# A change to a kernel

A Trainium2 kernel in raw Bass for eight cores. Each change is traced through the code before it is run; then its result is given, and at the end why.

## The inputs

From the reference program:

~~~python
D_MODEL = 1024
BATCH = 1
SEQ = 1024
DEPTH = 1
DN_HEADS = 8
DN_HEAD_DIM = 128
DN_WIDTH = DN_HEADS * DN_HEAD_DIM
CONV_K = 4
CHUNK = 64
S5_WIDTH = D_MODEL // 2
S5_GROUP = 16
S5_GROUPS = S5_WIDTH // S5_GROUP
S5_STATE = 64
EPS = 1e-6
IN_COLS = 4 * DN_WIDTH + 2 * DN_HEADS + 2 * S5_WIDTH + 2 * D_MODEL
kernel_name = 'hybrid_deltanet_s5_adaln_block'
_drawn_inputs = setup_inputs
def setup_inputs(seed: int = 0) -> dict:
    key = jax.random.key(seed)
    ks = jax.random.split(key, 24)
    nrm = jax.random.normal
    L_, D_ = DEPTH, D_MODEL
    dt_dn = jnp.exp(jax.random.uniform(ks[4], (L_, DN_HEADS), minval=np.log(1e-3), maxval=np.log(1e-1)))
    lam_re = -0.5 + 0.01 * nrm(ks[8], (L_, S5_GROUPS, S5_STATE))
    lam_im = jnp.broadcast_to(np.pi * jnp.arange(S5_STATE, dtype=jnp.float32), (L_, S5_GROUPS, S5_STATE))
    return {
        'x': nrm(ks[0], (BATCH, SEQ, D_)),
        'c': nrm(ks[1], (BATCH, D_)),
        'w_ada': nrm(ks[2], (L_, D_, 3 * D_)) * (0.5 * D_ ** -0.5),
        'b_ada': 0.01 * nrm(ks[3], (L_, 3 * D_)),
        'w_in': nrm(ks[5], (L_, D_, IN_COLS)) * D_ ** -0.5,
        'dn_conv_w': nrm(ks[6], (L_, CONV_K, 3 * DN_WIDTH)) * CONV_K ** -0.5,
        'dn_a_log': jnp.log(jax.random.uniform(ks[7], (L_, DN_HEADS), minval=1.0, maxval=16.0)),
        'dn_dt_bias': dt_dn + jnp.log(-jnp.expm1(-dt_dn)),
        'dn_norm_w': 1.0 + 0.02 * nrm(ks[9], (L_, DN_HEAD_DIM)),
        'w_proj_a': nrm(ks[10], (L_, DN_WIDTH, D_)) * DN_WIDTH ** -0.5,
        's5_lambda_re': lam_re,
        's5_lambda_im': lam_im,
        's5_log_dt': jax.random.uniform(ks[11], (L_, S5_GROUPS), minval=np.log(1e-3), maxval=np.log(1e-1)),
        's5_b_re': nrm(ks[12], (L_, S5_GROUPS, S5_STATE, S5_GROUP)) * (2 * S5_GROUP) ** -0.5,
        's5_b_im': nrm(ks[13], (L_, S5_GROUPS, S5_STATE, S5_GROUP)) * (2 * S5_GROUP) ** -0.5,
        's5_c_re': nrm(ks[14], (L_, S5_GROUPS, S5_GROUP, S5_STATE)) * S5_STATE ** -0.5,
        's5_c_im': nrm(ks[15], (L_, S5_GROUPS, S5_GROUP, S5_STATE)) * S5_STATE ** -0.5,
        's5_d': nrm(ks[16], (L_, S5_WIDTH)),
        's5_glu_w': nrm(ks[17], (L_, S5_WIDTH, S5_WIDTH)) * S5_WIDTH ** -0.5,
        's5_glu_b': 0.01 * nrm(ks[18], (L_, S5_WIDTH)),
        'w_proj_b': nrm(ks[19], (L_, S5_WIDTH, D_)) * S5_WIDTH ** -0.5,
        'w_out': nrm(ks[20], (L_, D_, D_)) * D_ ** -0.5,
        'final_norm_w': 1.0 + 0.02 * nrm(ks[21], (D_,)),
    }
def setup_inputs(seed=0):
    import zlib
    import numpy as np
    out = dict(_drawn_inputs(seed))
    spreads = {}
    factors = {'b_ada': 8.0,
     'dn_norm_w': 22.071,
     's5_lambda_re': 64.0,
     's5_lambda_im': 43.816,
     's5_log_dt': 54.088,
     's5_b_re': 54.088,
     's5_b_im': 62.424,
     's5_c_re': 54.032,
     's5_c_im': 60.472,
     's5_glu_b': 64.0,
     'final_norm_w': 7.864,
     's5_glu_w': 3.725}
    for name, (base, spread) in spreads.items():
        noise = np.random.default_rng([zlib.crc32(name.encode()), seed]).standard_normal(out[name].shape)
        drawn = base * np.exp(spread * noise) if base else spread * noise
        out[name] = __import__('jax').numpy.asarray(drawn.astype(out[name].dtype))
    for name, factor in factors.items():
        out[name] = (out[name] * factor).astype(out[name].dtype)
    return out
~~~

## The kernel

This version passes the check below. Parts that the changes do not touch are left out, as marked.

~~~python
from contextlib import ExitStack
import concourse.bass as bass
from concourse import mybir
CORES = 8
P = 128
D = 1024
T = 1024
OWN = T // CORES
HEADS, HD = 8, 128
KT = D // P
NT = T // P
HALF = T // 2
CONV_K = 4
QW = OWN + CONV_K
S5W, GROUPS, GI, PS = 512, 32, 16, 64
CT = S5W // P
CG = P // GI
STEP = 8
NCH = T // STEP
OC = OWN // STEP
NB = NT - 1
EPS = 1e-6
CW = 512
SUB = 16
# ... lines 25 to 34 left out
TILE_U, TILE_ZB, TILE_GLU, TILE_PB = 0, 4, 8, 10
# ... lines 36 to 54 left out
RX, RA = 3, 2
# ... lines 56 to 62 left out
SPLIT = [n for n in range(TILE_U, TILE_ZB)] + sorted(tile_of_head(t, s) for t in range(HEADS) for s in "qkv")
# ... lines 64 to 68 left out
def build_program(nc, a, out, y_dram, g_dram):
    ctx = ExitStack()
    with ctx:
# ... lines 72 to 74 left out
            return ctx.enter_context(nc.semaphore(name))
        sb = sb_in(ctx)
        cst = sb("cst", [P, NCONST, P])
        raw = sb("raw", [P, RW, D])
# ... lines 79 to 84 stand in the diff
        ident = cst[:, IDENT, :]
        w_landed = [sem(f"w_landed{n}") for n in range(RL)]
        w_hi, w_lo, w_lo_dve, w_used = sem("w_hi"), sem("w_lo"), sem("w_lo_dve"), sem("w_used")
# ... lines 88 to 99 left out
        def wait_read(eng, t):
            if t in SPLIT:
                wait_lo(eng, t)
            else:
                eng.wait_ge(w_used, t + 1)
# ... lines 105 to 114 left out
        def split_hi(act, t):
            wait_landed(act, t)
            n = SPLIT.index(t)
            if n >= RS:
                act.wait_ge(w_used, SPLIT[n - RS] + 1)
            act.activation(w_parts(t)[0], raw_of(t), ACT.Copy).then_inc(w_hi, 1)
        def split_lo(eng, t):
            eng.wait_ge(w_hi, SPLIT.index(t) + 1)
            hi, lo = w_parts(t)
            ins = eng.tensor_tensor(lo, raw_of(t), hi.bitcast(F32), ALU.subtract)
            ins.then_inc(w_lo_dve if t in LO_ON_DVE else w_lo, 1)
# ... lines 126 to 143 left out
        LR, LI, DTT, TH, LDT, NN, SN, SH, CC, MAG, T_A, T_B, DEN = range(13)
        Q = lambda n: q[:, n, :]
        s5_in, par, par_act, bb_done = sem("s5_in"), sem("par"), sem("par_act"), sem("bb_done")
# ... lines 147 to 151 left out
        def s5_sines(act):
            act.wait_ge(par, PAR_ANGLE)
            act.activation(Q(MAG), Q(LDT), ACT.Exp).then_inc(par_act, 1)
            act.activation(Q(SN), Q(TH), ACT.Sin).then_inc(par_act, 1)
            act.activation(Q(SH), Q(TH), ACT.Sin, scale=0.5).then_inc(par_act, 1)
        def s5_magnitudes(act):
            for k in range(OC):
                act.activation(mgk[:, k, :], Q(LDT), ACT.Exp, scale=float(STEP * k)).then_inc(par_act, 1)
            for k in range(NB):
                act.activation(mgk2[:, k, :], Q(LDT), ACT.Exp, scale=float(OWN * k)).then_inc(par_act, 1)
        def s5_params_pool(pool, bscr):
# ... lines 163 to 169 left out
            def link(ins):
                n[0] += 1
                ins.then_inc(bb_done, 1)
                pool.wait_ge(bb_done, n[0])
# ... lines 174 to 182 left out
        def s5_links(dve, n):
            def link(ins):
                n[0] += 1
                ins.then_inc(par, 1)
# ... lines 187 to 205 left out
        def s5_factor(dve, link, n, are, aim):
            tt = dve.tensor_tensor
            dve.wait_ge(par_act, 4)
            link(tt(Q(T_A), Q(SH), Q(SH), ALU.mult))
            link(dve.tensor_scalar(Q(CC), Q(T_A), -2.0, 1.0, ALU.mult, ALU.add))
            link(tt(are[:, 1, :], Q(MAG), Q(CC), ALU.mult))
            link(tt(aim[:, 1, :], Q(MAG), Q(SN), ALU.mult))
            link(dve.memset(are[:, 0, :], 1.0))
            link(dve.memset(aim[:, 0, :], 0.0))
            link(tt(Q(T_A), Q(LR), Q(LR), ALU.mult))
            link(tt(Q(T_B), Q(LI), Q(LI), ALU.mult))
            link(tt(Q(DEN), Q(T_A), Q(T_B), ALU.add))
            link(dve.reciprocal(Q(DEN), Q(DEN)))
            link(dve.tensor_scalar(Q(NN), are[:, 1, :], 1.0, None, ALU.subtract))
            link(tt(Q(T_A), Q(NN), Q(LR), ALU.mult))
            link(tt(Q(T_B), aim[:, 1, :], Q(LI), ALU.mult))
            link(tt(Q(T_A), Q(T_A), Q(T_B), ALU.add))
            link(tt(Q(T_A), Q(T_A), Q(DEN), ALU.mult))
            link(tt(Q(T_B), aim[:, 1, :], Q(LR), ALU.mult))
            link(tt(Q(TH), Q(NN), Q(LI), ALU.mult))
# ... lines 226 to 238 stand in the diff
                bi = aim[:, m:m + 1, :].to_broadcast([P, m, GROUPS])
                x0, x1 = pw[:, 0, 0:m, :], pw[:, 1, 0:m, :]
                link(tt(x0, sr, br, ALU.mult))
                link(tt(x1, si, bi, ALU.mult))
                link(tt(are[:, m + 1:2 * m + 1, :], x0, x1, ALU.subtract))
                link(tt(x0, sr, bi, ALU.mult))
                link(tt(x1, si, br, ALU.mult))
                link(tt(aim[:, m + 1:2 * m + 1, :], x0, x1, ALU.add))
            lo_, hi_ = slice(0, PS), slice(PS, P)
            for dst, rows, src, sgn in ((ua, lo_, are, 1.0), (ua, hi_, aim, 1.0), (va, lo_, aim, -1.0), (va, hi_, are, 1.0),
                                        (ca, lo_, are, 1.0), (ca, hi_, aim, -1.0), (cb, lo_, aim, -1.0), (cb, hi_, are, -1.0)):
                m = dst.shape[1]
                link(dve.tensor_scalar(dst[rows, :, :], src[rows, 0:m, :], sgn, None, ALU.mult))
# ... lines 252 to 258 stand in the diff
            bada = s1("bada", [P, 2 * KT])
            modT = s1("modT", [P, 2 * KT])
            mask = s1("mask", [P, NT])
            ss = s1("ss", [P, NT])
            rstd = s1("rstd", [P, NT])
            mhalf = s1("mhalf", [P, 1])
            x_in = [sem(f"x_in{n}") for n in range(RX)]
# ... lines 266 to 270 left out
            x_t, xT_done = sem("x_t"), sem("xT_done")
# ... lines 272 to 274 left out
            def h_lo(eng, k):
                eng.wait_ge(hH_done, k + 1)
                ins = eng.tensor_tensor(hL[:, k, :], xT[:, k, :], hH[:, k, :].bitcast(F32), ALU.subtract)
                ins.then_inc(hL_pool if k in HL_POOL else hL_dve, 1)
            p1 = s1("p1", [P, GROUPS, STEP + 1, GI])
# ... lines 280 to 282 left out
            tab2 = s1("tab2", [P, 2, GROUPS, STEP])
            dta = s1("dta", [P, 3, HEADS])
            baH = s1("baH", [P, KT, 2 * HEADS], F32R)
            baL = s1("baL", [P, KT, 2 * HEADS], F32R)
            xT_place = xT[:, :, :].rearrange("p k t -> p (k t)")
            un = xT_place[:, 0:P * GROUPS].rearrange("p (g j i) -> p g j i", j=STEP, i=GI)
# ... lines 289 to 297 stand in the diff
            bscr = early[:, 2 * P * STEP:3 * P * STEP].rearrange("p (a g i) -> p a g i", a=2, i=GI)
            rot = q[:, 0:4, :]
            dtb, alog, ea = (dta[:, n, :] for n in range(3))
            ct2, st2 = (tab2[:, n, :, :] for n in range(2))
            PcPs = tab2[:, :, :, :].rearrange("p a g c -> p (a g c)")[:, 0:2 * GROUPS * NB].rearrange("p (a g b) -> p a g b", a=2, b=NB)
            baW = mg0[:, :, :].rearrange("p g c -> p (g c)")[:, 0:KT * 2 * HEADS].rearrange("p (k c) -> p k c", k=KT)
            spots = areR[:, :, :].rearrange("p g c -> p (g c)")
# ... lines 305 to 308 left out
            dg = un[:, :, :, :].rearrange("p g j i -> p g (j i)")
            XO = mgk[:, :, :].rearrange("p k g -> p (k g)")[:, 0:GROUPS * (OC - 1)].rearrange("p (g c) -> p g c", g=GROUPS)
            yo = [t[0:OC, :, :, :].rearrange("c a g i -> c (a g i)").rearrange("c (j g i) -> c j g i", j=STEP, g=CG) for t in (s5b, s5c)]
            flat = lambda t: t.rearrange("p g c -> p (g c)")
            half2 = lambda t: (flat(t[:, :, :])[:, n * 512:(n + 1) * 512].rearrange("p (g c) -> p g c", g=GROUPS) for n in range(2))
# ... lines 314 to 320 stand in the diff
            names = ("s5tab", "s5_rev", "un_done", "ug_full", "ug_done", "w_ready", "wT_full", "w1_done", "X_full",
                     "own_done", "pre_done", "J_full", "state", "p_done", "K_full", "ksb_done", "ksb_d", "dg_zero", "y_full",
                     "yo_done", "ba_in", "baH_done", "baL_done", "ba_full", "ba_copied", "J_copied", "ba_t", "ba_nat", "col_act", "col_dve", "col_pe")
            (s5tab, s5_rev, un_done, ug_full, ug_done, w_ready, wT_full, w1_done, X_full, own_done, pre_done, J_full, state,
             p_done, K_full, ksb_done, ksb_d, dg_zero, y_full, yo_done, ba_in, baH_done, baL_done, ba_full, ba_copied, J_copied, ba_t, ba_nat,
# ... lines 326 to 332 left out
            v4 = lambda t: t[:, :, :].rearrange("p g (k i) -> p g k i", i=GI)
            wt2 = s5c[:, :, :, :].rearrange("p a g i -> p (a g i)").rearrange("p (g c) -> p g c", g=CG)
            Bb = lambda c, i: s5b[:, c, g8(i), :].unsqueeze(2).to_broadcast([P, CG, STEP, GI])
            Av = lambda t, i: t[:, :, g8(i)].rearrange("p k g -> p g k").unsqueeze(3).to_broadcast([P, CG, STEP, GI])
# ... lines 337 to 343 stand in the diff
                step(eng.tensor_tensor(p1[:, g8(i), :, :], C(0, STEP + 1), A(ca, STEP + 1), ALU.mult))
                step(eng.tensor_tensor(pt, C(1, STEP), A(cb, STEP), ALU.mult))
                eng.tensor_tensor(p1[:, g8(i), 0:STEP, :], p1[:, g8(i), 0:STEP, :], pt, ALU.add)
                step(eng.tensor_tensor(s5c[:, 1, g8(i), :], s5c[:, 1, g8(i), :], cb[:, STEP, g8(i)].unsqueeze(2).to_broadcast([P, CG, GI]), ALU.mult))
                step(eng.tensor_tensor(p1[:, g8(i), STEP, :], p1[:, g8(i), STEP, :], s5c[:, 1, g8(i), :], ALU.add))
            with nc.Block() as block:
                @block.sync
                def _(sp):
# ... lines 352 to 358 left out
                    for n in range(2):
                        sp.dma_start(xr[:, n, :], a["x"][n]).then_inc(x_in[n], 16)
                    sp.dma_start(cst[:, :, :], a["cst"]).then_inc(k_in, 16)
                    sp.dma_start(xr[:, 2, :], a["x"][2]).then_inc(x_in[2], 16)
# ... lines 363 to 366 left out
                        load_ada(f)
                    sp.dma_start(mask[:, :], a["mask"]).then_inc(mask_in, 16)
                    for f in range(2, 4):
# ... lines 370 to 376 stand in the diff
                    for t in range(RW, TILE_LATE):
                        load_w(sp, t)
                    for i in range(CT):
# ... lines 380 to 382 left out
                        for jr in range(STEP):
                            sp.dma_start(dg[jr * GI:(jr + 1) * GI, g8(i), (STEP - 1 - jr) * GI:P],
                                         taps_at[i % NK][0:GI, :, 0:(jr + 1) * GI]).then_inc(dg_in[i % NK], 16)
                    for n in range(NK):
                        sp.wait_ge(dg_in[n], 16 * STEP * CT // NK)
                    load_w(sp, TILE_LATE)
                    for i in range(CT):
                        sp.wait_ge(yo_done, 2 * i + 2)
                        sp.dma_start(y_dram.rearrange("(c j) x -> c j x", j=STEP)[:, :, i * P:(i + 1) * P],
                                     yo[i % NY].rearrange("c j g i -> c j (g i)")).then_inc(y_stored[i % NY], 16)
                    for n in range(NY):
                        sp.wait_ge(y_stored[n], 16 * CT // NY)
                    sp.wait_ge(g_stored, 16)
                @block.scalar
                def _(act):
                    act.dma_start(cT[:, :], a["cT"]).then_inc(small_in, 16)
                    act.dma_start(bada[:, :], a["bada"]).then_inc(small_in, 16)
                    def evict_x(n):
                        act.wait_ge(x_t, n + 1)
                        if n + RX < NT:
                            act.dma_start(xr[:, n % RX, :], a["x"][n + RX]).then_inc(x_in[n % RX], 16)
                        act.activation(xT[:, :, n * P:(n + 1) * P], ps[:, 2 * (n % 2):2 * (n % 2) + 2, :].rearrange("p a (k t) -> p (a k) t", k=4),
                                       ACT.Copy).then_inc(xT_done, 1)
                    for n in range(NT):
                        act.wait_ge(x_in[n % RX], 16 * (n // RX + 1))
                        if n:
                            act.wait_ge(sq_done, n)
                        act.activation(ps[:, 6:8, :].rearrange("p a b -> p (a b)"), xr[:, n % RX, :], ACT.Square, accum_out=ss[:, n:n + 1]).then_inc(sq_done, 1)
                        if n >= 1:
# ... lines 412 to 419 stand in the diff
                        act.wait_ge(mod_done, 5 * (half + 1))
                        for k in range(k0, k0 + KT // 2 + 1):
                            if k < k0 + KT // 2:
# ... lines 423 to 426 left out
                    act.wait_ge(xT_done, NT)
                    scaled_and_split(0)
                    split_hi(act, 0)
# ... lines 430 to 444 stand in the diff
                        act.wait_ge(wT_full, i + 1)
                        if i >= 1:
                            act.wait_ge(X_full, i)
                        for n in range(2):
# ... lines 449 to 455 stand in the diff
                            act.activation(taps_at[i % NK][0:GI, 4 * n:4 * n + 4, :], ps[0:GI, 6 + n, :].rearrange("p (g c) -> p g c", g=4), ACT.Copy).then_inc(ksb_done, 1)
                    act.wait_ge(ba_full, 1)
                    act.activation(baT, ps[0:2 * HEADS, 4:6, :].rearrange("p a b -> p (a b)"), ACT.Copy).then_inc(ba_copied, 1)
                    act.wait_ge(J_full, 1)
                    act.activation(rr[:, :, 1:OC], ps[:, 1, 0:GROUPS * (OC - 1)].rearrange("p (g c) -> p g c", g=GROUPS), ACT.Copy).then_inc(J_copied, 1)
# ... lines 461 to 466 left out
                    for i in range(CT):
# ... lines 468 to 470 left out
                        for n in range(2):
                            act.activation(yo[i % NY][:, :, 4 * n:4 * n + 4, :].rearrange("c j g i -> c g j i"),
                                           ps[0:OC, 4 + 2 * (i % 2) + n, :].rearrange("c (g j i) -> c g j i", g=4, j=STEP), ACT.Copy).then_inc(yo_done, 1)
# ... lines 474 to 480 left out
                def _(pool):
# ... lines 482 to 494 left out
                    def step(ins):
                        m[0] += 1
                        ins.then_inc(p_done, 1)
                        pool.wait_ge(p_done, m[0])
                    pool.wait_ge(par, PAR_DONE)
# ... lines 500 to 506 stand in the diff
                    pool.memset(mg0[:, :, 0:1], 0.0).then_inc(s5_rev, 1)
                    pool.wait_ge(par_act, PAR_ACT)
                    pool.tensor_copy(mg0[:, :, 1:OC], mgk[:, 1, :].unsqueeze(2).to_broadcast([P, GROUPS, OC - 1])).then_inc(s5_rev, 1)
                    pool.wait_ge(ug_full, 8)
                    pool.memset(dg[:, :, :], 0.0).then_inc(dg_zero, 1)
                    for i in range(1, CT):
                        if i == 1:
                            pool.wait_ge(s5tab, NDVE)
# ... lines 515 to 521 stand in the diff
                    pool.wait_ge(wT_full, CT)
                    pool.tensor_tensor(d1[:, :, 1:OC], XO, ct[:, :, 1:OC], ALU.mult).then_inc(s5_rev, 1)
                    pool.wait_ge(J_copied, 1)
                    pool.tensor_tensor(rr[:, :, 1:OC], rr[:, :, 1:OC], st_[:, :, 1:OC], ALU.mult).then_inc(s5_rev, 1)
                    pool.wait_ge(s5_rev, 4)
                    pool.tensor_tensor(d1[:, :, 1:OC], d1[:, :, 1:OC], rr[:, :, 1:OC], ALU.add).then_inc(s5_rev, 1)
                @block.tensor
                def _(pe):
                    def transpose_x(n):
# ... lines 531 to 533 left out
                        for k in range(KT):
                            tr = pe.transpose(ps[:, 2 * (n % 2) + k // 4, k % 4 * P:(k % 4 + 1) * P], xr[:, n % RX, k * P:(k + 1) * P], ident)
                        tr.then_inc(x_t, 1)
# ... lines 537 to 557 left out
                    for t in range(TILE_U, TILE_ZB):
                        wait_lo(pe, t)
                        for kk in range(2):
                            k = 2 * (t - TILE_U) + kk
                            pe.wait_ge(hL_pool if k in HL_POOL else hL_dve, len([n for n in range(k + 1) if (n in HL_POOL) == (k in HL_POOL)]))
                            for jr in range(STEP):
                                mm = product3(pe, ps[:, jr, :], hH[:, k, STEP - 1 - jr::STEP], hL[:, k, STEP - 1 - jr::STEP],
                                              *(w[:, kk * CW:(kk + 1) * CW] for w in w_parts(t)), k == 0, k == KT - 1)
                        mm.then_inc(w_used, 1)
                    pe.wait_ge(un_done, STEP)
                    for b in range(8):
                        for n in range(4):
                            tr = pe.transpose(ps[:, b, n * P:(n + 1) * P], un[:, 4 * b + n, :, :].rearrange("p j i -> p (j i)"), ident)
                        tr.then_inc(ug_full, 1)
# ... lines 572 to 591 stand in the diff
                            mm = pe.matmul(ps[0:GI, 6 + n // 4, n % 4 * P:(n % 4 + 1) * P], bbst[:, gr, :],
                                           p1[:, gr, 0:STEP, :].rearrange("p k i -> p (k i)"), start=True, stop=True)
                        mm.then_inc(K_full, 1)
                    def chunk_states(i):
# ... lines 596 to 598 left out
                        for n in range(CG):
                            mm = pe.matmul(ps[:, 2 + n // 4, n % 4 * P:(n % 4 + 1) * P], w1[:, n, :], ug[:, i * CG + n, :], start=True, stop=True)
                        mm.then_inc(X_full, 1)
                    def decay_and_beta(i):
                        if i == 0:
                            pe.wait_ge(baL_done, 1)
                        for k in range(i * KT // CT, (i + 1) * KT // CT):
# ... lines 606 to 615 left out
                    pe.wait_ge(own_done, CT)
                    pe.matmul(ps[:, 1, 0:GROUPS * (OC - 1)], cst[:, JSWAP, :], flat(XO), start=True, stop=True).then_inc(J_full, 1)
                    pe.wait_ge(pre_done, 4 * CT)
# ... lines 619 to 636 left out
                    for n in range(NK):
                        pe.wait_ge(dg_in[n], 16 * STEP * CT // NK)
                    pe.wait_ge(ksb_done, 2 * CT)
# ... lines 640 to 642 left out
                    pe.matmul(ps[:, 3, :], cst[:, JSWAP, :], flat(t2), start=True, stop=True).then_inc(J_full, 1)
# ... lines 644 to 656 left out
                def _(dve):
                    def normalise(n):
                        dve.wait_ge(sq_done, n + 1)
                        dve.tensor_scalar(ss[:, n:n + 1], ss[:, n:n + 1], 1.0 / D, EPS, ALU.mult, ALU.add).then_inc(ms_done, 1)
                        dve.wait_ge(rstd_done, n + 2)
                        dve.tensor_scalar(xr[:, n % RX, :], xr[:, n % RX, :], rstd[:, n:n + 1], None, ALU.mult).then_inc(xn_done, 1)
                    def column_block(f):
                        m, half = ADA[f]
                        dve.wait_ge(ada_used, 2 * f + 2)
                        dve.tensor_tensor(pick[:, :, :], ps[:, 4 + f % 2, :].rearrange("p (q d) -> p q d", q=4),
                                          cst[:, IDENT:IDENT + 1, :].to_broadcast([P, 4, P]), ALU.mult).then_inc(ada_out, 1)
# ... lines 668 to 673 left out
                    dve.tensor_copy(cB[:, :, :], cT[:, :].unsqueeze(2).to_broadcast([P, KT, P])).then_inc(cB_done, 1)
                    def one_plus_scale(half, n):
                        dve.wait_ge(mod_done, n - 1)
                        sc = modT[:, KT + 4 * half:KT + 4 * half + 4]
# ... lines 678 to 696 stand in the diff
                        xk = xT[:, k, :].rearrange("p (n t) -> p n t", n=NT)
                        dve.scalar_tensor_tensor(xk, mask[:, :].unsqueeze(2).to_broadcast([P, NT, P]), modT[:, k:k + 1], xk, ALU.mult, ALU.add).then_inc(hf_done, 1)
                    for k in range(KT // 2):
                        shifted(k)
                        if k:
# ... lines 702 to 707 stand in the diff
                        shifted(k)
# ... lines 709 to 745 stand in the diff
                        tt(v4(dgw), Bb(0, i), Av(ua, i), ALU.mult).then_inc(w_ready, 1)
                        if i == 0:
                            tt(v4(tmp), Bb(1, i), Av(va, i), ALU.mult).then_inc(w_ready, 1)
                            dve.wait_ge(w_ready, 2)
                            tt(v4(dgw), v4(dgw), v4(tmp), ALU.add).then_inc(w_ready, 1)
                            dve.wait_ge(w_ready, 3)
                    def taps(i):
                        if i >= 1:
                            dve.wait_ge(ksb_d, i)
# ... lines 755 to 768 stand in the diff
                            m[0] += 1
                            tt(dst[:, :, OC - 1 - k], src[:, :, k], mgk[:, k, :], ALU.mult).then_inc(s5tab, 1)
                    for k in range(NB):
                        for dst, src in ((are2R, ct2), (aim2R, st2)):
# ... lines 773 to 778 stand in the diff
                            powers(i + 1)
                        taps(i)
                        dve.wait_ge(X_full, i + 1)
                        X = ps[:, 2:4, :].rearrange("p a (g c) -> p (a g) c", g=4)
                        dve.tensor_copy(XO[:, g8(i), :], X[:, :, NCH - OC:NCH - 1]).then_inc(own_done, 1)
                        Xb = X[:, :, 0:NB * OC].rearrange("p g (b c) -> p g b c", c=OC)
                        for n, power in enumerate((areR, aimR)):
                            tt(pr, Xb, power[:, g8(i), :].unsqueeze(2).to_broadcast([P, CG, NB, OC]), ALU.mult).then_inc(pre_done, 1)
# ... lines 787 to 790 left out
                    def state_step(ins):
                        n_state[0] += 1
                        ins.then_inc(state, 1)
# ... lines 794 to 813 left out
                    dve.tensor_tensor(z, ba[:, :, HEADS:2 * HEADS].rearrange("p n h -> p h n"),
                                      dtb.unsqueeze(2).to_broadcast([P, HEADS, NT]), ALU.add).then_inc(ba_nat, 1)
# ... lines 816 to 820 left out
                    dve.scalar_tensor_tensor(g, az, -1.0,
                                             ea.unsqueeze(2).to_broadcast([P, HEADS, NT]), ALU.mult, ALU.mult).then_inc(col_dve, 1)
# ... lines 823 to 836 left out
        with ExitStack() as c4:
# ... lines 838 to 856 left out
            with nc.Block() as block:
# ... lines 858 to 868 left out
                def _(pe):
# ... lines 870 to 880 left out
                    for t in range(TILE_ZB, TILE_GLU):
# ... lines 882 to 885 left out
                        mm.then_inc(w_used, 1)
# ... lines 887 to 891 left out
                    for t in range(TILE_GLU, TILE_PB):
# ... lines 893 to 896 left out
                        mm.then_inc(w_used, 1)
# ... lines 898 to 904 left out
                    for t in range(TILE_PB, TILE_DN):
# ... lines 906 to 909 left out
                        mm.then_inc(w_used, 1)
                @block.scalar
                def _(act):
# ... lines 913 to 918 left out
                    act.wait_ge(w_used, TILE_GLU)
# ... lines 920 to 928 left out
                    act.wait_ge(w_used, TILE_DN)
# ... lines 930 to 934 left out
                def _(dve):
                    dve.tensor_tensor(hO[:, :, :], hH[:, :, T - OWN:T].bitcast(F32), hL[:, :, T - OWN:T].bitcast(F32), ALU.add).then_inc(own_ready, 1)
                    dve.wait_ge(gate_in, 48)
                    dve.tensor_copy(cB[:, :, :], cT[:, :].unsqueeze(2).to_broadcast([P, KT, P])).then_inc(cB4_done, 1)
# ... lines 939 to 947 left out
                    dve.wait_ge(w_used, TILE_PB)
# ... lines 949 to 967 left out
        with ExitStack() as c5:
# ... lines 969 to 978 left out
            Y = [s5(f"Y{n}", [P, NT, P]) for n in range(2)]
# ... lines 980 to 993 left out
            flat = lambda t: t[:, :, :].rearrange("p n d -> p (n d)")
# ... lines 995 to 1017 left out
            AB, LB, SB, CB = 2, 4, 6, 7
# ... lines 1019 to 1057 left out
            def own_unit(pe, block_no, u):
# ... lines 1059 to 1064 left out
                if u % 2 == 1:
                    mm.then_inc(w_used, 1)
            def head_unit(pe, t, u):
# ... lines 1068 to 1079 left out
                if k == KT - 1:
                    if s != "q" and half == 0:
                        mm.then_inc(S["half_full"], 1)
                    else:
                        mm.then_inc(w_used, 1)
            def projection_unit(pe, i):
# ... lines 1086 to 1095 left out
                if n:
                    mm.then_inc(w_used, 1)
# ... lines 1098 to 1106 left out
            with nc.Block() as block:
                @block.sync
                def _(sp):
                    sp.dma_start(cw[:, :, :], a["conv"]).then_inc(S["cw_in"], 16)
                    sp.dma_start(eye16[:, :], a["eye16"]).then_inc(S["cw_in"], 16)
                    def load_decay(h):
# ... lines 1113 to 1115 left out
                        sp.dma_start(flat(rg[h % 2]), g_dram[h * NT:(h + 1) * NT, :].rearrange("n t -> (n t)").unsqueeze(0).to_broadcast([P, T])).then_inc(S["rg_in"][h % 2], 16)
# ... lines 1117 to 1272 left out
                def _(act):
                    def evict(h, s, half):
# ... lines 1275 to 1277 left out
                        else:
                            act.wait_ge(w_used, tile_of_head(h, s) + 1)
# ... lines 1280 to 1335 left out
                    def own(block_no):
                        name = OWN_BLOCKS[block_no]
                        act.wait_ge(w_used, tile_of_own(block_no) + OWN_TILES)
# ... lines 1339 to 1500 left out
                def _(dve):
# ... lines 1502 to 1535 left out
                    def system(h, g):
# ... lines 1537 to 1541 left out
                        for n in range(GT):
                            c = GT * g + n
                            ins = dve.scalar_tensor_tensor(N_[:, c, :], rg[h % 2][:, c, :], csc[:, h % 2, C3, c:c + 1], ps[:, AB + g, n * P:(n + 1) * P],
                                                           ALU.mult, ALU.mult)
                        ins.then_inc(a_free[g], 1)
# ... lines 1547 to 1556 left out
                    def blocks_inverse(h):
                        dve.wait_ge(S["n16_done"], 5 * (h + 1))
                        dve.tensor_copy(X16[:, :, :], eye16[:, :].unsqueeze(1).to_broadcast([P, NT, SUB])).then_inc(S["sub_done"], 1)
                    def substitution(h, i):
# ... lines 1561 to 1564 left out
                        tt(row16(w), row16(w), N16[:, :, i:w].to_broadcast([P, NT, w]), ALU.mult).then_inc(S["sub_done"], 1)
# ... lines 1566 to 1584 left out
                    def second_x(h):
                        for g in range(NQ):
                            dve.wait_ge(y_done[g], (NL - 1) * h + 1)
                            for k in range(2):
                                ins = dve.transpose(diag32(X, g, k, 32 * k), diag32(Y[h % 2], g, 2 * k, 64 * k))
                            ins.then_inc(x_done[g], 1)
                    def level_y(h, l):
                        for g in range(NQ):
                            dve.wait_ge(y_lev[g], (NL - 1) * h + l)
                            Yh, new = Y[h % 2], lev_y(g)
                            if l == 1:
                                yv = quad(Yh, g).rearrange("p n (q two b) -> p (n q) two b", two=2, b=SUB)[:, :, 1, :]
                                ins = tt(yv, yv, new.rearrange("p n (q b) -> p (n q) b", b=SUB), ALU.add)
                            elif l == 2:
                                for k in range(2):
                                    ins = dve.tensor_copy(diag32(Yh, g, 2 * k, 64 * k + 32), new[32 * k:32 * k + 32, :, 32 * k:32 * k + 32])
                            else:
                                ins = dve.tensor_copy(quad(Yh, g)[0:PS, :, PS:P], new[0:PS])
                            ins.then_inc(y_done[g], 1)
# ... lines 1604 to 1623 left out
                    def done_heads(s):
# ... lines 1625 to 1635 left out
                        elif s in (4, 5):
                            dve.wait_ge(S["ro_done"], 1)
                            dve.wait_ge(S["on_done"], 2)
                            for k in range(GT * (s - 4), min(GT * (s - 3), heads)):
                                ins = dve.scalar_tensor_tensor(Oall[:, k, :], Oall[:, k, :], ro[:, k:k + 1], zraw[:, k * HD:(k + 1) * HD],
                                                               ALU.mult, ALU.mult)
                            ins.then_inc(S["on_done"], 1)
# ... lines 1643 to 1718 left out
        with ExitStack() as c7:
# ... lines 1720 to 1743 left out
            with nc.Block() as block:
# ... lines 1745 to 1752 left out
                def _(pe):
# ... lines 1754 to 1760 left out
                    mm.then_inc(w_used, 1)
# ... lines 1762 to 1767 left out
                    for t in range(TILE_OUT, NTILES):
# ... lines 1769 to 1774 left out
                        mm.then_inc(w_used, 1)
# ... lines 1776 to 1796 left out
                def _(dve):
# ... lines 1798 to 1802 left out
                    dve.scalar_tensor_tensor(yb[:, :], gtan[:, D:2 * D], 1.0, yb[:, :], ALU.add, ALU.mult).then_inc(Z["mb7_done"], 1)
                    wait_z(dve, "ro_done", 2)
                    dve.scalar_tensor_tensor(Oall[:, LH, :], Oall[:, LH, :], ro[:, LH:], zraw[:, LH * HD:], ALU.mult, ALU.mult).then_inc(Z["on_done"], 1)
                    dve.wait_ge(w_used, TILE_OUT)
# ... lines 1807 to 1812 left out
                    dve.wait_ge(w_used, NTILES)
# ... lines 1814 to 1819 left out
                    dve.tensor_scalar(ss7[:, :], ss7[:, :], 1.0 / D, EPS, ALU.mult, ALU.add).then_inc(Z["res_dve"], 1)
# ... lines 1821 to 1877 left out
    for core in range(CORES):
# ... lines 1879 to 1898 left out
~~~

## The check

Each version is built for the chip and then run in the instruction-level simulator with its race detector on. The run must end, and the outputs must be finite and agree with the reference within bounds. A version can fail by a data race, a semaphore race, a deadlock, NaN or inf, wrong values, a read of memory that it has not written, or a refusal by the build. The simulator fills memory that was never written with NaN and refuses most reads of bytes that still belong to an earlier tile.

## Change 1, to the kernel above

~~~diff
--- before.py
+++ after.py
@@ -79,6 +79,7 @@
         wH = sb("wH", [P, RS, D], F32R)
         wL = sb("wL", [P, RS, D], F32R)
         cols = sb("cols", [P, HEADS, NCOL, NT])
+        h_at = nc.sbuf_base
         hH = sb("hH", [P, KT, T], F32R)
         hL = sb("hL", [P, KT, T], F32R)
         ps = ctx.enter_context(nc.psum_tensor("ps", [P, 8, 512], F32))
@@ -226,13 +227,15 @@
             link(tt(Q(T_B), Q(T_B), Q(TH), ALU.subtract))
             link(tt(Q(T_B), Q(T_B), Q(DEN), ALU.mult))
             assert n[0] == PAR_FACTOR
-        def s5_powers(dve, link, n, are, aim, pw):
+        def s5_rotations(dve, link):
             tt = dve.tensor_tensor
             for _r in range(3):
                 link(tt(Q(DEN), Q(CC), Q(CC), ALU.mult))
                 link(tt(Q(NN), Q(SN), Q(SN), ALU.mult))
                 link(dve.scalar_tensor_tensor(Q(SN), Q(CC), 2.0, Q(SN), ALU.mult, ALU.mult))
                 link(tt(Q(CC), Q(DEN), Q(NN), ALU.subtract))
+        def s5_powers(dve, link, n, are, aim, pw):
+            tt = dve.tensor_tensor
             for m in (1, 2, 4):
                 sr, si = are[:, 1:m + 1, :], aim[:, 1:m + 1, :]
                 br = are[:, m:m + 1, :].to_broadcast([P, m, GROUPS])
@@ -252,7 +255,8 @@
             assert n[0] == PAR_DONE, n[0]
         with ExitStack() as c1:
             s1 = sb_in(c1)
-            xr = s1("xr", [P, RX, D])
+            xr = nc.alloc_sbuf_tensor_at("xr", [P, RX, D], F32, offset=h_at + KT // 2 * T * 4)
+            tables = s1("tables", [P, 3 * D])
             xT = s1("xT", [P, KT, T])
             wada = s1("wada", [P, RA, KT // 2, CW])
             cT = s1("cT", [P, KT])
@@ -289,9 +293,8 @@
             ug = xT_place[:, P * GROUPS:(P + NCH) * GROUPS].rearrange("p (g c) -> p g c", g=GROUPS)
             ada_place = wada[:, :, :, :].rearrange("p r k c -> p (r k c)")
             dgw, tmp, w1, ksb = (ada_place[:, n * CG * P:(n + 1) * CG * P].rearrange("p (g c) -> p g c", g=CG) for n in range(4))
-            xr_place = xr[:, :, :].rearrange("p n d -> p (n d)")
-            ct, st_, areR, aimR, mg0 = (xr_place[:, n * GROUPS * OC:(n + 1) * GROUPS * OC].rearrange("p (g c) -> p g c", g=GROUPS) for n in range(5))
-            are2R, aim2R = (xr_place[:, 5 * GROUPS * OC + n * GROUPS * NB:5 * GROUPS * OC + (n + 1) * GROUPS * NB].rearrange("p (g c) -> p g c", g=GROUPS)
+            ct, st_, areR, aimR, mg0 = (tables[:, n * GROUPS * OC:(n + 1) * GROUPS * OC].rearrange("p (g c) -> p g c", g=GROUPS) for n in range(5))
+            are2R, aim2R = (tables[:, 5 * GROUPS * OC + n * GROUPS * NB:5 * GROUPS * OC + (n + 1) * GROUPS * NB].rearrange("p (g c) -> p g c", g=GROUPS)
                             for n in range(2))
             are, aim = (early[:, n * (STEP + 1) * GROUPS:(n + 1) * (STEP + 1) * GROUPS].rearrange("p (k g) -> p k g", g=GROUPS) for n in range(2))
             pw = early[:, 2 * (STEP + 1) * GROUPS:(2 * (STEP + 1) + 8) * GROUPS].rearrange("p (a k g) -> p a k g", a=2, g=GROUPS)
@@ -314,7 +317,7 @@
             (d1, rr), (t1, t2), (SS, bb) = half2(dgw), half2(tmp), half2(w1)
             b1, b2 = bb[:, :, 0:NB], bb[:, :, NB:2 * NB]
             pr = flat(tmp[:, :, :])[:, 0:CG * NB * OC].rearrange("p (g b c) -> p g b c", g=CG, b=NB)
-            tab4 = [flat(tmp[:, :, :])[:, n * 512:n * 512 + GROUPS * STEP].rearrange("p (g c) -> p g c", g=GROUPS) for n in range(2)]
+            tab4 = [flat(t[:, :, :])[:, 0:GROUPS * STEP].rearrange("p (g c) -> p g c", g=GROUPS) for t in (areR, aimR)]
             baT = s5c[0:2 * HEADS, :, :, :].rearrange("p a g i -> p (a g i)")
             NY = 2
             COL_AFTER = 2
@@ -337,7 +340,8 @@
             skip = q[0:GI, NN:NN + CG * GI // GROUPS, :].rearrange("p a g -> p (a g)").rearrange("p (g i) -> p g i", g=CG)
             NTAB = 68
             PSTEPS = 4
-            NDVE = NTAB + PSTEPS
+            OUT_POOL = CT // 2
+            NDVE = NTAB + 2 * OC + 2 * NB + PSTEPS * (CT - OUT_POOL)
             def output_powers(eng, i, step, pt):
                 C = lambda c, n: s5c[:, c, g8(i), :].unsqueeze(2).to_broadcast([P, CG, n, GI])
                 A = lambda t, n: t[:, 0:n, g8(i)].rearrange("p k g -> p g k").unsqueeze(3).to_broadcast([P, CG, n, GI])
@@ -370,7 +374,6 @@
                         load_ada(f)
                     for t in range(RW):
                         load_w(sp, t)
-                    sp.wait_ge(x_t, NT)
                     sp.dma_start(baW, a["wba"]).then_inc(ba_in, 16)
                     sp.dma_start(dtb, a["dtb"]).then_inc(ba_in, 16)
                     sp.dma_start(alog, a["alog"]).then_inc(ba_in, 16)
@@ -412,8 +415,9 @@
                             evict_x(n - 1)
                         if n == 2:
                             s5_step_size(act)
-                        if n == 3:
                             s5_sines(act)
+                        if n == 5:
+                            s5_magnitudes(act)
                     evict_x(NT - 1)
                     def scaled_and_split(half):
                         k0 = half * KT // 2
@@ -430,15 +434,14 @@
                     split_hi(act, 1)
                     scaled_and_split(1)
                     split_hi(act, 2)
-                    s5_magnitudes(act)
                     split_hi(act, 3)
                     act.wait_ge(ba_in, 48)
                     act.activation(baH[:, :, :], baW, ACT.Copy).then_inc(baH_done, 1)
                     act.activation(ea, alog, ACT.Exp).then_inc(col_act, 1)
                     act.wait_ge(w_used, TILE_ZB)
-                    for jr in range(STEP):
+                    for jr in range(0, STEP, 2):
                         act.activation(un[:, :, jr, :], ps[:, jr, :].rearrange("p (g i) -> p g i", i=GI), ACT.Copy).then_inc(un_done, 1)
-                    for b in range(8):
+                    for b in range(0, 8, 2):
                         act.wait_ge(ug_full, b + 1)
                         act.activation(ug[:, 4 * b:4 * b + 4, :], ps[:, b, :].rearrange("p (g c) -> p g c", g=4), ACT.Copy).then_inc(ug_done, 1)
                     for i in range(CT):
@@ -449,7 +452,7 @@
                             act.activation(w1[:, 4 * n:4 * n + 4, :], ps[:, n, :].rearrange("p (g s) -> p g s", g=4), ACT.Copy).then_inc(w1_done, 1)
                         act.wait_ge(K_full, i + 1)
                         if i == 0:
-                            act.wait_ge(p_done, PSTEPS * (CT - 1))
+                            act.wait_ge(p_done, PSTEPS * OUT_POOL)
                         if i >= NK:
                             act.wait_ge(dg_in[i % NK], 16 * STEP * (i // NK))
                         for n in range(2):
@@ -500,7 +503,6 @@
                     pt = ksb[:, :, :].rearrange("p g (k i) -> p g k i", i=GI)
                     output_powers(pool, 0, step, pt)
                     output_powers(pool, 1, step, pt)
-                    output_powers(pool, 2, step, pt)
                     pool.wait_ge(baH_done, 1)
                     pool.tensor_tensor(baL[:, :, :], baW, baH[:, :, :].bitcast(F32), ALU.subtract).then_inc(baL_done, 1)
                     pool.wait_ge(baL_done, 1)
@@ -515,7 +517,7 @@
                         else:
                             pool.wait_ge(w_ready, 2 * i + 1)
                         pool.tensor_tensor(v4(wt2), Bb(1, i), Av(va, i), ALU.mult).then_inc(p_done, 1)
-                        pool.wait_ge(p_done, PSTEPS * (CT - 1) + i)
+                        pool.wait_ge(p_done, PSTEPS * OUT_POOL + i)
                         pool.wait_ge(w_ready, 2 * i + 2)
                         pool.tensor_tensor(v4(dgw), v4(dgw), v4(wt2), ALU.add).then_inc(w_ready, 1)
                     pool.wait_ge(own_done, CT)
@@ -572,20 +574,18 @@
                     def weights(i):
                         pe.wait_ge(w_ready, 2 * i + 3)
                         if i == 0:
-                            pe.wait_ge(ug_done, 2)
+                            pe.wait_ge(ug_done, 8)
                         else:
                             pe.wait_ge(w1_done, 2 * i)
                         for n in range(CG):
                             tr = pe.transpose(ps[:, n // 4, n % 4 * P:(n % 4 + 1) * P], dgw[:, n, :], ident)
                         tr.then_inc(wT_full, 1)
                     def kernel_taps(i):
-                        if i < CT - 1:
+                        if i < OUT_POOL:
                             pe.wait_ge(p_done, PSTEPS * (i + 1))
                         else:
                             pe.wait_ge(s5tab, NDVE)
-                        if i == 0:
-                            pe.wait_ge(ug_done, 8)
-                        else:
+                        if i:
                             pe.wait_ge(ksb_done, 2 * i)
                         for n in range(CG):
                             gr = i * CG + n
@@ -678,19 +678,54 @@
                         dve.tensor_scalar(sc, sc, 1.0, None, ALU.add).then_inc(mod_done, 1)
                     n_par = [0]
                     link = s5_links(dve, n_par)
+                    tt = dve.tensor_tensor
+                    m = [0]
+                    def step(ins):
+                        m[0] += 1
+                        ins.then_inc(s5tab, 1)
+                        dve.wait_ge(s5tab, m[0])
+                    def rotate():
+                        step(tt(rot[:, 2, :], rot[:, 0, :], rot[:, 0, :], ALU.mult))
+                        step(tt(rot[:, 3, :], rot[:, 1, :], rot[:, 1, :], ALU.mult))
+                        step(dve.scalar_tensor_tensor(rot[:, 1, :], rot[:, 0, :], 2.0, rot[:, 1, :], ALU.mult, ALU.mult))
+                        step(tt(rot[:, 0, :], rot[:, 2, :], rot[:, 3, :], ALU.subtract))
+                    def table_start(c_, s_):
+                        step(dve.memset(c_[:, :, 0:1], 1.0))
+                        step(dve.memset(s_[:, :, 0:1], 0.0))
+                        step(dve.tensor_copy(c_[:, :, 1:2], rot[:, 0, :].unsqueeze(2)))
+                        step(dve.tensor_copy(s_[:, :, 1:2], rot[:, 1, :].unsqueeze(2)))
+                        rotate()
+                    def table_double(c_, s_, k):
+                        cr = rot[:, 0, :].unsqueeze(2).to_broadcast([P, GROUPS, k])
+                        sr = rot[:, 1, :].unsqueeze(2).to_broadcast([P, GROUPS, k])
+                        x0, x1 = tab4[0][:, :, 0:k], tab4[1][:, :, 0:k]
+                        step(tt(x0, c_[:, :, 0:k], cr, ALU.mult))
+                        step(tt(x1, s_[:, :, 0:k], sr, ALU.mult))
+                        step(tt(c_[:, :, k:2 * k], x0, x1, ALU.subtract))
+                        step(tt(x0, c_[:, :, 0:k], sr, ALU.mult))
+                        step(tt(x1, s_[:, :, 0:k], cr, ALU.mult))
+                        step(tt(s_[:, :, k:2 * k], x0, x1, ALU.add))
+                        rotate()
                     for n in range(3):
                         normalise(n)
                     s5_angle(dve, link, n_par)
+                    s5_factor(dve, link, n_par, are, aim)
                     dve.wait_ge(k_in, 16)
-                    for n in range(3, 5):
-                        normalise(n)
+                    normalise(3)
+                    s5_rotations(dve, link)
+                    normalise(4)
                     column_block(0)
-                    for n in range(5, 7):
-                        normalise(n)
-                    s5_factor(dve, link, n_par, are, aim)
+                    normalise(5)
+                    s5_powers(dve, link, n_par, are, aim, pw)
+                    normalise(6)
+                    step(dve.tensor_copy(rot[:, 0, :], Q(CC)))
+                    step(dve.tensor_copy(rot[:, 1, :], Q(SN)))
+                    table_start(ct, st_)
+                    table_double(ct, st_, 2)
                     column_block(1)
                     one_plus_scale(0, 5)
                     normalise(7)
+                    table_double(ct, st_, 4)
                     dve.wait_ge(mask_in, 16)
                     def shifted(k):
                         dve.wait_ge(hs_done, k + 1)
@@ -702,6 +737,7 @@
                             h_lo(dve, k - 1)
                     h_lo(dve, KT // 2 - 1)
                     column_block(2)
+                    table_double(ct, st_, 8)
                     column_block(3)
                     one_plus_scale(1, 10)
                     for k in range(KT // 2, KT):
@@ -709,37 +745,6 @@
                         if k - 1 >= KT // 2 and k - 1 not in HL_POOL:
                             h_lo(dve, k - 1)
                     h_lo(dve, KT - 1)
-                    tt = dve.tensor_tensor
-                    m = [0]
-                    def step(ins):
-                        m[0] += 1
-                        ins.then_inc(s5tab, 1)
-                        dve.wait_ge(s5tab, m[0])
-                    def rotate():
-                        step(tt(rot[:, 2, :], rot[:, 0, :], rot[:, 0, :], ALU.mult))
-                        step(tt(rot[:, 3, :], rot[:, 1, :], rot[:, 1, :], ALU.mult))
-                        step(dve.scalar_tensor_tensor(rot[:, 1, :], rot[:, 0, :], 2.0, rot[:, 1, :], ALU.mult, ALU.mult))
-                        step(tt(rot[:, 0, :], rot[:, 2, :], rot[:, 3, :], ALU.subtract))
-                    def table(c_, s_, n):
-                        step(dve.memset(c_[:, :, 0:1], 1.0))
-                        step(dve.memset(s_[:, :, 0:1], 0.0))
-                        step(dve.tensor_copy(c_[:, :, 1:2], rot[:, 0, :].unsqueeze(2)))
-                        step(dve.tensor_copy(s_[:, :, 1:2], rot[:, 1, :].unsqueeze(2)))
-                        k = 2
-                        while k < n:
-                            rotate()
-                            cr = rot[:, 0, :].unsqueeze(2).to_broadcast([P, GROUPS, k])
-                            sr = rot[:, 1, :].unsqueeze(2).to_broadcast([P, GROUPS, k])
-                            x0, x1 = tab4[0][:, :, 0:k], tab4[1][:, :, 0:k]
-                            step(tt(x0, c_[:, :, 0:k], cr, ALU.mult))
-                            step(tt(x1, s_[:, :, 0:k], sr, ALU.mult))
-                            step(tt(c_[:, :, k:2 * k], x0, x1, ALU.subtract))
-                            step(tt(x0, c_[:, :, 0:k], sr, ALU.mult))
-                            step(tt(x1, s_[:, :, 0:k], cr, ALU.mult))
-                            step(tt(s_[:, :, k:2 * k], x0, x1, ALU.add))
-                            k *= 2
-                        rotate()
-                    s5_powers(dve, link, n_par, are, aim, pw)
                     def powers(i):
                         if i >= 1:
                             dve.wait_ge(wT_full, i)
@@ -755,14 +760,9 @@
                         step(tt(skip, cst[0:GI, IDENT:IDENT + 1, 0:GI].to_broadcast([GI, CG, GI]), s5d[:, g8(i)].unsqueeze(2).to_broadcast([GI, CG, GI]), ALU.mult))
                         dve.wait_ge(ksb_done, 2 * i + 2)
                         tt(taps_at[i % NK][0:GI, :, 0:GI], taps_at[i % NK][0:GI, :, 0:GI], skip, ALU.add).then_inc(ksb_d, 1)
-                    step(dve.tensor_copy(rot[:, 0, :], Q(CC)))
-                    step(dve.tensor_copy(rot[:, 1, :], Q(SN)))
-                    output_powers(dve, CT - 1, step, v4(tmp))
-                    dve.wait_ge(bb_done, 9)
-                    powers(0)
-                    table(ct, st_, OC)
-                    table(ct2, st2, STEP)
-                    assert m[0] == NDVE, m[0]
+                    table_start(ct2, st2)
+                    table_double(ct2, st2, 2)
+                    table_double(ct2, st2, 4)
                     dve.wait_ge(par_act, PAR_ACT)
                     for k in range(OC):
                         for dst, src in ((areR, ct), (aimR, st_)):
@@ -773,6 +773,17 @@
                             m[0] += 1
                             tt(dst[:, :, NB - 1 - k], src[:, :, k], mgk2[:, k, :], ALU.mult).then_inc(s5tab, 1)
                     dve.wait_ge(s5tab, m[0])
+                    for i in range(OUT_POOL, CT):
+                        output_powers(dve, i, step, v4(tmp))
+                    assert m[0] == NDVE, m[0]
+                    dve.wait_ge(bb_done, 9)
+                    powers(0)
+                    dve.wait_ge(w_used, TILE_ZB)
+                    for jr in range(1, STEP, 2):
+                        dve.tensor_copy(un[:, :, jr, :], ps[:, jr, :].rearrange("p (g i) -> p g i", i=GI)).then_inc(un_done, 1)
+                    for b in range(1, 8, 2):
+                        dve.wait_ge(ug_full, b + 1)
+                        dve.tensor_copy(ug[:, 4 * b:4 * b + 4, :], ps[:, b, :].rearrange("p (g c) -> p g c", g=4)).then_inc(ug_done, 1)
                     dve.wait_ge(s5_rev, 2)
                     for i in range(CT):
                         if i + 1 < CT:
~~~

### Trace

1. The hunks, in order.
- `h_at` records `nc.sbuf_base` before `hH`.
- `s5_powers` is split, and its three rotations become `s5_rotations`.
- `xr` moves to `h_at + KT // 2 * T * 4`. A new `tables` [P, 3072] takes its old place and holds `ct, st_, areR, aimR, mg0, are2R, aim2R`.
- `tab4` moves from `tmp` to `areR`/`aimR`.
- `OUT_POOL` = 2 and `NDVE` is recomputed.
- SP drops `wait_ge(x_t, NT)` before `baW`.
- ACT runs sines at n=2 and magnitudes at n=5, and evicts only even `un`/`ug` banks.
- Pool loses `output_powers(2)`, and the `p_done` bounds change.
- PE waits for `ug_done` 8 in `weights(0)`.
- DVE builds factors, powers and tables early. It runs `output_powers` for i=2,3 before `bb_done` 9, then evicts odd banks.

2. Space and the alias. `xr` was 3*1024*4 = 12 KiB and `tables` is 12 KiB, so the scoped total is equal. The tables use 5*512 + 2*224 = 3008 of 3072 elements. `hH` is 8*1024*4 = 32 KiB, and `xr` covers bytes 16 to 28 KiB, which is `hH[:, 4:7, :]`. Does ACT overwrite rows still in use? `scaled_and_split(0)` writes k=0..3, and the second half comes later. Before either, `act.wait_ge(xT_done, NT)` follows `x_t` 8, which follows every transpose of `xr` and so every normalise. That closes it.

3. The SP wait. It protected `mg0` while it lay in `xr`. `baW` is 128 elements of `mg0`, now in `tables`, which no x tile touches. Pool's memset of `mg0` comes after `baL_done`, and so after ACT's and Pool's reads. Closed.

4. Deadlock at the early sines? ACT at n=2 has issued Square 2, done `evict_x(1)` and `s5_step_size`, then waits for `PAR_ANGLE`. DVE needs `sq_done` 3, already supplied, for normalise(2), then runs `s5_angle`. Factor waits for `par_act` 4 = one step size plus three sines, all issued before Square 3. normalise(3..7) and `column_block` keep their relative order. No cycle appears in the printed lines.

5. Magnitudes read `Q(LDT)` (index 4) and write `mgk`/`mgk2`. DVE's `rot` is q 0..3, and factor and rotations write other indices. `par_act` reaches 4+16+7 = 27. `rot[:, 3]` overwrites `TH`, whose sine reads are behind `par_act` 4. Closed.

6. Counts. Old tables: 2 copies, 4+3*10+4 = 38, and 4+2*10+4 = 28, giving 68. New: 2, 8+3*10 = 38, 8+2*10 = 28, again 68. Then 2*16 + 2*7 = 46 increments and 4 steps for each of two `output_powers`: 68+46+8 = 122. `NDVE` = 68+32+14+4*2 = 122. `par` keeps its sequence angle, factor, rotations, powers, so both asserts hold. Pool makes 8 steps; `PSTEPS * OUT_POOL` = 8, and with i it gives 9, 10, 11. Closed.

7. `tab4` in `areR`/`aimR`: 256 of 512 elements, viewed as 32 by 8, with k at most 8. The products into `areR` start after the last `table_double`, whose `step` waits. How the left-out lines use `spots` is not shown.

8. Does Pool now touch `wada` too early? `pt = ksb` is `wada`'s last 1024 elements, and `PAR_DONE` now arrives before `column_block(1)`, so that wait no longer protects ada tiles 1 to 3. Pool's code from its `PAR_DONE` wait to its end is printed and contains no `h_lo`, so the `HL_POOL` ones lie before that wait. DVE calls `h_lo` for all k<4 unconditionally, so `HL_POOL` holds k of at least 4. Those wait for `hH_done` 5 or more, behind ACT's `mod_done` 10, behind `column_block(3)` and `ada_used` 8. Closed by `eng.wait_ge(hH_done, k + 1)`.

9. Shared evictions. ACT reads banks 0,2,4,6 and DVE 1,3,5,7, both after `w_used` 4. PE waits for `un_done` 8, the total, before rewriting any bank. For `ug`, each reader waits for `ug_full` b+1 while PE writes later banks. `weights(0)` waits for `ug_done` 8, also a total, so no partial count can be met by the wrong engine. PSUM reads on DVE are legal, and each bank has one reader. Closed.

10. `output_powers(2)` on DVE. It writes `p1[:, 16:24]`, with a group size of 9*16 = 144: elements 2304 to 3455 of flat `p1`. Its `pt` is `tmp`, which is `wada` space free after `column_block(3)`. Its `s5c` groups differ from Pool's. Does another user of that part of `p1` exist? `are`, `aim`, `pw` take `early[0:832]` and `bscr` takes `early[2048:3072]`, Pool's scratch in `s5_params_pool(pool, bscr)`.

11. Where is `early`? Its definition is left out. Printed lines narrow it. DVE writes `are[:, 1]` before normalise(7) in the old order, which excludes `xr`. Old powers ran after every DVE `h_lo`, which excludes live `hH`/`hL`. `xT` and `wada` were busy at factor time. `p1` is idle until `output_powers` and has 4608 elements. Old Pool blocks 0..2 end at 3456, beyond 3072, and the old DVE block 3 started at 3456. So `bscr` lay wholly inside Pool's blocks, ordered by Pool's own links. Under this reading block 2 now overlaps `bscr` in 2304..3071.

12. What orders Pool's `bscr` accesses before DVE's block 2? The new lines are `for i in range(OUT_POOL, CT): output_powers(dve, i, step, v4(tmp))`, and only then `dve.wait_ge(bb_done, 9)`. DVE's earlier waits are `par`, `par_act`, `s5tab`, `hs_done`, `hH_done`, `mask_in`, `k_in`, `ada_used`, `sq_done` and `rstd_done`. Only `rstd_done` may come from Pool: with `mhalf` it looks like a power on Pool, last needed at 9 in normalise(7). If the parameters follow the last rstd in Pool's left-out lines, that wait does not cover them. PE waits for `hL_pool`, but DVE does not wait for `w_used` until after both output blocks. So the printed lines order nothing here. In the usual schedule Pool is long finished, so values would be right, yet the accesses are unordered.

13. Weighing. Alias, counts, bank sharing and the early `PAR_DONE` all close. What remains is block 2 of `p1` against `bscr`, ahead of the `bb_done` wait. It rests on `early` being `p1` and on Pool doing its parameters after rstd. Both are likely but unseen. The forecast is a data race in SBUF. Should the change pass, the riskiest access is the `xr` alias, closed by `xT_done`.

Verdict before the run: it fails with a data race (chance of passing: 42 in 100).

### Result

The version failed with a data race.

~~~text
RaceCondition: Single-core race (core 0)
WRITE(p1) without proper synchronization with prior op READ(p1) which is Pool instruction #21, but this WRITE is only synchronized with Pool instructions through #14.
Prior Instruction I-362 :  PL TensorCopy wait:S[bb_done]>=6 out=[dt.float32@s5b_set:[[1024, 128], [1, 512]]] in=[dt.float32@p1_set+2048:[[4608, 128], [1, 512]]]  update:S[bb_done]++1
Current Instruction I-1466 : DVE TensorTensor wait:S[s5tab]>=114 out=[dt.float32@p1_set+2304:[[4608, 128], [1, 1152]]] in=[dt.float32@s5c_set+256:[[1024, 128], [16, 8], [0, 9], [1, 16]], dt.float32@ca_set+16:[[288, 128], [1, 8], [32, 9], [0, 16]]] op=AluOpType.mult  update:S[s5tab]++1
~~~

## Trying a fix

Step 12 found it. Pool #21 reads `p1` elements 2048 to 2559 while `bb_done` rises from 6; DVE block 2 writes 2304 to 3455, synchronized only through Pool #14. The wait for `bb_done` 9 must precede the `OUT_POOL` loop.

~~~diff
--- before.py
+++ after.py
@@ -774,8 +774,8 @@
                             tt(dst[:, :, NB - 1 - k], src[:, :, k], mgk2[:, k, :], ALU.mult).then_inc(s5tab, 1)
                     dve.wait_ge(s5tab, m[0])
+                    dve.wait_ge(bb_done, 9)
                     for i in range(OUT_POOL, CT):
                         output_powers(dve, i, step, v4(tmp))
                     assert m[0] == NDVE, m[0]
-                    dve.wait_ge(bb_done, 9)
                     powers(0)
                     dve.wait_ge(w_used, TILE_ZB)
~~~

Block 2 now follows the whole Pool chain that reads and writes `bscr`, including the read by #21. No count or space total changes. A cycle is unlikely, because DVE has issued its factor, powers and every `h_lo` before the wait, as in the version before the change. The remaining risk is a fault later than this write, in the shared `un` and `ug` evictions or in left-out aliases; their printed waits cover totals. Chance of passing: 86 in 100.

The patched version passed the check.

The run confirms that this order passes; the patched version was not run on a chip. It cures the fault. It gives up overlap of blocks 2 and 3 with Pool's remaining links, though block 3 starts at 3456, beyond `bscr`. "the whole Pool chain" is likely, resting on left-out lines. "their printed waits cover totals" is false for `ug_full, b + 1`; `un_done` 8 and `ug_done` 8 are totals. The wait on `ug_full` is still sound, because PE alone raises that count, in bank order.

## Why change 1 failed

The rule comes from the code and the message: accesses by two engines to the same bytes, at least one of them a write and with no draining barrier between them, need a semaphore path between them, direct or through another engine. Before the change, Pool wrote block 2 itself, after its own `pool.wait_ge(bb_done, n[0])` links, and DVE's early block 3 lay beyond `bscr`.

On a chip the engines run independently, and the Trainium skill's architecture page calls unsynchronised access to the same memory a real hazard. A late Pool could copy overwritten `bscr` values into `s5b`; whether timing would expose it is not run.

The trace in hindsight. Steps 10 to 12 decided it. One false detail: step 4, "one step size plus three sines"; `s5_sines` issues one `ACT.Exp` and two `ACT.Sin`, though the total of 4 holds. Step 12's list of DVE's earlier waits is also incomplete: it omits the printed `dve.wait_ge(mod_done, n - 1)` in `one_plus_scale`. The message shows that no earlier wait, listed or not, ordered DVE behind the Pool read. Step 11 inferred the place of `early`, whose definition is left out, from printed lines, and step 12 guessed that Pool's parameters follow its rstd work. The message settles the first, because `bscr` proves to lie in `p1`. It settles what the second was needed for, that DVE's waits reach Pool only before that read; the source of `rstd_done` stays unseen. "Pool is long finished" in step 12 is not run. The patched version passed with only the `bb_done` wait moved, so the run found no fault in the alias, the counts or the shared evictions.

To carry over. When a block of work moves from one engine to another, compute the bytes it writes and check that the moved block is ordered, directly or through another engine, behind the old engine's earlier uses of those bytes. A wait that comes after the block does not do this.
